# A change to a kernel

A Trainium2 kernel in raw Bass. Each change is traced through the code before it is run; then its result is given, and at the end why.

## The inputs

From the reference program:

~~~python
D_MODEL = 2048
BATCH = 1
SEQ = 256
DEPTH = 1
A_HEADS = 16
A_KV_HEADS = 4
A_HEAD_DIM = 64
A_GROUP = A_HEADS // A_KV_HEADS
WINDOW = 128
A_BLOCK = 128
A_Q_WIDTH = A_HEADS * A_HEAD_DIM
A_KV_WIDTH = A_KV_HEADS * A_HEAD_DIM
N_BUCKETS = 32
MAX_DISTANCE = 128
B_HEADS = 4
B_KEY_DIM = 128
B_VAL_DIM = 256
B_QK_WIDTH = B_HEADS * B_KEY_DIM
B_V_WIDTH = B_HEADS * B_VAL_DIM
B_GATE_RANK = 16
B_GATE_TAU = 16.0
B_CHUNK = 64
D_FF = -(-(8 * D_MODEL) // (3 * 256)) * 256
EPS = 1e-6
NEG_INF = -1e30
IN_SPLITS = (A_Q_WIDTH, A_KV_WIDTH, A_KV_WIDTH,
             B_QK_WIDTH, B_QK_WIDTH, B_V_WIDTH, B_GATE_RANK, B_V_WIDTH,
             D_MODEL, D_MODEL)
IN_WIDTH = sum(IN_SPLITS)
CHUNK = 64
Q_BLOCK = 128
CONV_WIDTH = 1024
CONV_K = 3
MLA_HEADS = 16
Q_LORA = 512
KV_LORA = 512
QK_NOPE = 128
QK_ROPE = 64
V_HEAD = 128
MLA_WIDTH = MLA_HEADS * V_HEAD
ROPE_THETA = 10000.0
MEM_TOKENS = 256
MEM_HEADS = 4
MEM_HEAD_DIM = 256
MEM_WIDTH = MEM_HEADS * MEM_HEAD_DIM
def setup_inputs(seed=0):
    out = dict(first_inputs(seed))
    for name, value in second_inputs(seed + 1).items():
        if name != "x":
            out[name + "_2"] = value
    return out
def setup_inputs(seed=0):
    import zlib
    import numpy as np
    out = dict(_drawn_inputs(seed))
    spreads = {}
    factors = {'norm_mix_g': 3.198,
     'sinks': 20.586,
     'b_gate': 3.283,
     'gla_norm_g': 7.158,
     'norm_ffn_g': 3.615,
     'norm_g_2': 4.453,
     'mla_q_norm_g_2': 39.067,
     'mla_kv_norm_g_2': 45.684,
     'mla_qn_nope_g_2': 40.134,
     'mla_qn_rope_g_2': 56.894,
     'mla_kn_nope_g_2': 42.416,
     'mla_kn_rope_g_2': 60.505,
     'mem_norm_g_2': 36.856,
     'mem_qn_g_2': 38.818,
     'mem_kn_g_2': 44.351}
    for name, (base, spread) in spreads.items():
        noise = np.random.default_rng([zlib.crc32(name.encode()), seed]).standard_normal(out[name].shape)
        drawn = base * np.exp(spread * noise) if base else spread * noise
        out[name] = __import__('jax').numpy.asarray(drawn.astype(out[name].dtype))
    for name, factor in factors.items():
        out[name] = (out[name] * factor).astype(out[name].dtype)
    return out
~~~

## The kernel

This version passes the check below. Parts that the changes do not touch are left out, as marked.

~~~python
from contextlib import ExitStack, contextmanager
import numpy as np
import concourse.bass as bass
from concourse import mybir
ALU = mybir.AluOpType
ACT = mybir.ActivationFunctionType
AX = mybir.AxisListType
F32 = mybir.dt.float32
F32R = mybir.dt.float32r
I32 = mybir.dt.int32
P = 128
S = 256
T = S // P
D = 2048
KT = D // P
CW = 512
# ... lines 17 to 55 left out
GRAN = 1024
RAW, SPL = 8, 4
BIASW = 384
BCOPY = 16
def shape_constants():
# ... lines 61 to 71 left out
    at, cols, o = {}, [], 0
    for name, a in parts.items():
        a = np.asarray(a, np.float32)
        at[name] = (o, a.shape[1])
        o += a.shape[1]
        cols.append(a)
    return at, np.ascontiguousarray(np.concatenate(cols, 1))
# ... lines 79 to 89 left out
class Count:
    def __init__(self):
        self.n, self.i, self.stride = 0, None, 0
    def at(self, k=0):
        v = self.n + k
        return v if self.i is None else v + self.i * self.stride
    def next(self, by=1):
        self.n += by
        return self.at()
    def rounds(self, size, k=0):
        v = (self.n + k) // size
        return v if self.i is None else v + self.i * (self.stride // size)
    def slot(self, size, k=0):
        assert self.stride % size == 0
        return (self.n + k) % size
# ... lines 105 to 108 left out
        for c, by in counts.items():
            c.i, c.stride = i, by
        yield i
        for c, by in counts.items():
            assert c.n - starts[c] == by, (c.n - starts[c], by)
    for c, by in counts.items():
        c.i, c.stride, c.n = None, 0, starts[c] + n * by
def need(eng, sem, value):
    if isinstance(value, int) and value <= 0:
        return
    eng.wait_ge(sem, value)
class Chunk:
    def __init__(self, name, x, x0, kts, per, w, weight, col, step=0):
        self.name, self.x, self.x0, self.kts, self.per, self.w = name, x, x0, kts, per, w
        self.stacked = name in STACKED
        self.weight, self.col, self.step = weight, col, step
        self.grans = kts // per
STACKED = ("glow", "kr")
def segments():
    def one(name, x, x0, kts, weight, col, w=CW, per=2):
        return (name, 1, [Chunk(name, x, x0, kts, per, w, weight, col)])
# ... lines 130 to 137 left out
    out += [one("glow", "A", 0, KT, "w_in", C1["glow"], w=RANK, per=16)]
# ... lines 139 to 153 left out
    out += [one("kr", "A", 0, KT, "w_in_2", C2["kr"], w=DR, per=8)]
    out += [one("ckv", "A", 0, KT, "w_in_2", C2["ckv"])]
    for h in range(2):
        for n in ("cg", "u", "bg", "cz"):
            out += [one(n, "A", 0, KT, "w_in_2", C2[n] + h * CW)]
    mla = []
    for k in range(4):
        mla += [Chunk("uq", "B", 8, 4, 2, 384, "w_uq_2", k * 384, 4 * 384), Chunk("ukv", "B", 12, 4, 2, CW, "w_ukv_2", k * CW, 4 * CW)]
        j = k // 2
        if k % 2 == 0:
            mla += [Chunk("mz", "A", 0, KT, 2, CW, "w_in_2", C2["mz"] + j * CW, 2 * CW)]
        else:
            mla += [Chunk("gc", "A", 0, KT, 2, CW, "w_in_2", C2["gc"] + j * CW, 2 * CW),
                    Chunk("conv_out", "B", 0, 8, 2, CW, "w_conv_out_2", j * CW, 2 * CW)]
    out += [("mla", 2, mla)]
    out += [one("gm", "A", 0, KT, "w_in_2", C2["gm"] + k * CW) for k in range(4)]
    out += [one("mla_out", "B", 0, KT, "w_mla_out_2", k * CW) for k in range(4)]
    out += [one("w_o", "A", 0, KT, "w_o_2", k * CW) for k in range(4)]
    return out
FIRST = ("ob", "gate_a", "gate_b")
GATED = {"ob": "silu", "gate_a": "sigmoid", "ge": "sigmoid", "mz": "silu", "gc": "sigmoid", "gm": "sigmoid"}
TIMES = ("proj_a",)
SECOND = ("ez", "ge", "cz", "mz", "gc", "gm")
# ... lines 177 to 182 stand in the diff
    ALL = [(c, k) for _, n, cs in SEG for k in range(n) for c in cs]
    with ExitStack() as ctx:
        def sb(name, shape, dt=F32):
            return ctx.enter_context(nc.sbuf_tensor(name, shape, dt))
        def sem(name):
            return ctx.enter_context(nc.semaphore(name))
        raw = sb("raw", [P, RAW, GRAN])
        w_hi = sb("w_hi", [P, SPL, GRAN], F32R)
        w_lo = sb("w_lo", [P, SPL, GRAN], F32R)
        w_hi32 = w_hi[:].bitcast(F32)
        XH = {n: sb(f"x_hi_{n}", [P, KT, S], F32R) for n in "AB"}
        XL = {n: sb(f"x_lo_{n}", [P, KT, S], F32R) for n in "AB"}
        xres = sb("xres", [P, T, D])
        stage = sb("stage", [P, 4, CW])
        work = sb("work", [P, 2048])
        etmp = sb("etmp", [P, T, CW])
        arena = sb("arena", [P, 54 * 256])
        cst = sb("cst", [P, CONST.shape[1]])
        gcol = sb("gcol", [P, NG])
        rope_g = sb("rope_g", [P, 2, DR])
        cs = sb("cs", [P, T, 2, 32])
# ... lines 204 to 267 left out
        squared = area(16, 8).rearrange("p (k t n) -> p k t n", k=2, t=T)
        ezs = area(32, 4).rearrange("p (t n) -> p t n", t=T)
        eq_squares = area(0, 4).rearrange("p (t n) -> p t n", t=T)
        eqT = area(36, 2).rearrange("p (k s) -> p k s", k=2)
        grow_first, grow = arena[0:GAINS[0][1], 0:P], arena[0:NG - GAINS[0][1], P:2 * P]
        x_squared = area(24, 16).rearrange("p (k t n) -> p k t n", k=4, t=T)
        turns_at = area(52, 0.75).rearrange("p (k n) -> p k n", k=3)
        r_one, r_one_half = sm[:, 64:66], sm[:, 66:68]
        r_final, r_two_half = sm[:, 108:110], sm[:, 112:114]
        r_half, r_square = sm[:, 114:116], sm[:, 116:118]
        r_mem, r_mem_half = sm[:, 118:120], sm[:, 120:122]
        r_two, r_two_square, r_two_square_half = sm[:, 122:124], sm[:, 124:126], sm[:, 126:128]
        def cols(x, k):
            return x[:, k] if len(x.shape) == 4 else x[:, :, k * CW:(k + 1) * CW]
        acc = [ctx.enter_context(nc.psum_tensor(f"acc{i}", [P, T, 512], F32)) for i in range(2)]
        bankt = ctx.enter_context(nc.psum_tensor("banks", [P, 4, 512], F32))
        landed = [sem(f"landed{i}") for i in range(RAW)]
        hi_done, lo_done = sem("hi_done"), sem("lo_done")
        w_used = sem("w_used")
        acc_free = [sem("acc_free0"), sem("acc_free1")]
        unit_src, unit_done, unit_free = sem("unit_src"), sem("unit_done"), sem("unit_free")
        act_req, act_done = sem("act_req"), sem("act_done")
        step = sem("step")
        astep = sem("astep")
        x_in = [sem(f"x_in{k}") for k in range(4)]
        c_in, g_in, small_in = sem("c_in"), sem("g_in"), sem("small_in")
        ident_in, first_gain_in = sem("ident_in"), sem("first_gain_in")
        b_in, b_row, b_ready = sem("b_in"), sem("b_row"), sem("b_ready")
        gla_in, mem_in, fin_in = sem("gla_in"), sem("mem_in"), sem("fin_in")
        squares_done = sem("squares_done")
        x_split, ff_split, part_done = sem("x_split"), sem("ff_split"), sem("part_done")
        scored = sem("scored")
        stored = sem("stored")
        out_ready = sem("out_ready")
        block = ctx.enter_context(nc.Block())
        def weight_src(c, g, i):
            w = ap[c.weight]
            col = c.col if c.step == 0 else c.col + i * c.step
            v = w.rearrange("(k p) n -> p k n", p=P)[:, g * c.per:(g + 1) * c.per, :]
            return v[:, :, bass.ds(col, c.w)]
        @block.sync
        def _(sp):
            def x_quarter(k):
                sp.dma_start(cols(xres, k), cols(ap["x"].rearrange("(t p) n -> p t n", p=P), k)).then_inc(x_in[k], 16)
            def constants():
                sp.dma_start(cst[:, P:], ap["const"][:, P:]).then_inc(c_in, 16)
                o = 0
                for nm, rows in GAINS[1:]:
                    sp.dma_start(grow[o:o + rows, :], ap[nm].rearrange("(r p) -> r p", p=P)).then_inc(g_in, 16)
                    o += rows
                sp.dma_start(onehot, ap["onehot"]).then_inc(b_in, 16)
                sp.dma_start(rel_b, ap["rel_bias"]).then_inc(b_in, 16)
                sp.dma_start(bmask, ap["bias_mask"]).then_inc(b_in, 16)
                sp.dma_start(sinks[:], ap["sinks"].rearrange("(a n) -> a n", a=1).to_broadcast([P, AH])).then_inc(small_in, 16)
                sp.dma_start(rope_g[:, 0, :], ap["mla_qn_rope_g_2"].rearrange("(a n) -> a n", a=1).to_broadcast([P, DR])).then_inc(small_in, 16)
# ... lines 323 to 329 stand in the diff
                    need(sp, lo_done, G.at(1 - RAW))
                    s = G.slot(RAW)
# ... lines 332 to 337 stand in the diff
                        constants()
                def body(i):
                    for c in chunks:
                        for g in range(c.grans):
                            granule(c.per * c.w, weight_src(c, g, i), c.per)
                if n <= 2:
                    for i in range(n):
                        body(i)
                else:
                    with engine_loop(sp, n, {G: sum(c.grans for c in chunks)}) as i:
                        body(i)
                if name == "kva":
                    sp.wait_ge(b_ready, 16)
                    for q in range(0, P, BCOPY):
                        shifted = bass.AP(scratch.tensor, P - 1 - q, [[BIASW, BCOPY], [P * (BIASW + 1), AH], [1, 2 * P]])
                        sp.dma_start(bias_t[q:q + BCOPY], shifted).then_inc(b_ready, 16)
            for k in range(3):
# ... lines 355 to 364 stand in the diff
            mm = pe.matmul
            def granule(c, g, bank, first_k=0, last_k=None):
                pe.wait_ge(lo_done, G.at(1))
                s = G.slot(SPL)
                per, w = c.per, c.w
                hi = w_hi[:, s, 0:per * w].rearrange("p (k n) -> p k n", k=per)
                lo = w_lo[:, s, 0:per * w].rearrange("p (k n) -> p k n", k=per)
                for k in range(per):
                    kt = g * per + k
                    for t in range(T):
                        xh = XH[c.x][:, c.x0 + kt, t * P:(t + 1) * P]
                        xl = XL[c.x][:, c.x0 + kt, t * P:(t + 1) * P]
                        o = acc[bank][:, t, 0:w]
                        mm(o, xh, hi[:, k, :], start=(kt == first_k), stop=False)
                        mm(o, xh, lo[:, k, :], start=False, stop=False)
                        last = mm(o, xl, hi[:, k, :], start=False, stop=(kt == (last_k or c.kts) - 1))
                last.then_inc(w_used, 1)
                G.n += 1
            def stacked(c):
                w = c.w
                o = acc[C.slot(2)][:, 0, 0:S]
                for g in range(c.grans):
                    pe.wait_ge(lo_done, G.at(1))
                    both = w_hi[:, G.slot(SPL), 0:2 * c.per * w].rearrange("p (k n) -> p k n", k=c.per)
                    for k in range(c.per):
                        kt = g * c.per + k
# ... lines 391 to 393 left out
                    G.n += 1
# ... lines 395 to 434 left out
            def unit(fill, taken=False):
                pe.wait_ge(unit_src, U.at(1))
                if taken:
                    pe.wait_ge(unit_free, U.at())
                need(pe, unit_free, U.at(-3))
                u = U.slot(4)
                last = fill(bankt[:, u, :], stage[:, u, :])
                last.then_inc(unit_done, 1)
                U.n += 1
# ... lines 444 to 456 left out
            def turn_from(v, c0):
                def fill(b, s):
                    for k in range(2):
                        for t in range(T):
                            last = tr(b[:, (2 * k + t) * P:(2 * k + t + 1) * P], v[:, t, c0 + k * P:c0 + (k + 1) * P])
                    return last
                return fill
            def turn_quarter(v):
                unit(turn_from(v, 0))
                unit(turn_from(v, 256))
            def with_turn(c, v, waits=()):
                need(pe, acc_free[C.slot(2)], C.rounds(2))
                for g in range(c.grans):
                    if g in waits:
                        activations()
                    if g == 2:
                        turn_quarter(v)
                    granule(c, g, C.slot(2))
                C.n += 1
            def product_and_turn(name, total, into):
                one(name)
                for k in range(3):
                    with_turn(next_one(name), cols(total, k))
                with_turn(next_one(into), cols(total, 3), (0, 2, 4, 6))
            def turn_x(k):
                pe.wait_ge(x_in[k], 16)
                turn_quarter(cols(xres, k))
# ... lines 484 to 490 stand in the diff
            for g in range(c.grans):
                activations()
                granule(c, g, C.slot(2))
                if g in (0, 2, 4):
                    turn_x(g // 2 + 1)
            C.n += 1
            pe.wait_ge(c_in, 16)
            pe.wait_ge(g_in, 16 * (len(GAINS) - 1))
            unit(lambda b, s: tr(b[:, 0:NG - GAINS[0][1]], grow))
            pe.wait_ge(b_in, 16 * 3)
            unit(lambda b, s: mm(b[0:AH, 0:BIASW], rel_b, onehot, start=True, stop=True))
            for name in ("qa", "kva"):
                one(name)
                for _ in range(4):
                    unit(lambda b, s: turn_four(b, s, 2))
            background("qb", "kb", "vb", "vb", "ob", "ob", "glow")
            back(2)
            for _ in range(2):
                unit(turn_four)
            back(1)
            for g in range(AKV):
                for b in range(T):
# ... lines 513 to 525 left out
                    for u in range(nblk // 4):
# ... lines 527 to 530 left out
                        unit(fill)
# ... lines 532 to 540 left out
                    unit(fill)
# ... lines 542 to 546 left out
            for t in range(T):
                unit(lambda bk, s, t=t: mm(bk, glT[0:2 * RANK, t * P:(t + 1) * P], w_up[0:2 * RANK, :], start=True, stop=True))
            back(3)
            for t in range(T):
                unit(lambda bk, s, t=t: mm(bk, con("tri"), loga[:, t, :], start=True, stop=True))
                unit(lambda bk, s, t=t: mm(bk, con("after"), loga[:, t, :], start=True, stop=True))
                back(2)
                unit(lambda bk, s, t=t: turn_four(bk, qb[:, t, :]))
                unit(turn_four)
# ... lines 556 to 562 left out
            unit(fill)
            back(1)
            for h in range(BH):
# ... lines 566 to 570 left out
                def products(ns, h=h):
                    def fill(bk, s):
                        for j, n in enumerate(ns):
# ... lines 574 to 587 left out
                unit(scores)
                unit(products((0, 2)))
                unit(products((1,)))
                back(3)
                unit(read_out)
                back(3)
                unit(turn_pair)
# ... lines 595 to 600 left out
            for k in range(3):
                with_turn(next_one("w_out"), cols(xres, k))
            with_turn(chunks[0], cols(xres, 3), (0, 2, 4, 6))
            chunk(chunks[1])
            def ffn_pair(mem=None):
                chunk(chunks[0])
                for _ in range(2):
                    unit(turn_pair)
                if mem is None:
                    chunk(chunks[1])
                else:
                    with_turn(chunks[1], cols(memx, mem))
# ... lines 613 to 616 left out
            def with_pairs(c, at):
                need(pe, acc_free[C.slot(2)], C.rounds(2))
                for g in range(c.grans):
                    if g == at:
                        unit(turn_pair)
                        unit(turn_pair)
# ... lines 623 to 631 left out
            def down_step(o, k, s, quarters, first, last):
                for t in range(T):
                    xh, xl = XH["B"][:, k, t * P:(t + 1) * P], XL["B"][:, k, t * P:(t + 1) * P]
                    for q in quarters:
                        hi, lo = w_hi[:, s, q * CW:(q + 1) * CW], w_lo[:, s, q * CW:(q + 1) * CW]
                        mm(o[q][t], xh, hi, start=first, stop=False)
                        mm(o[q][t], xh, lo, start=False, stop=False)
                        ins = mm(o[q][t], xl, hi, start=False, stop=last)
                return ins
            def down_pass(o, part):
                for j in range(FG):
                    FS.n += 1
                    pe.wait_ge(ff_split, FS.n)
                    if part and j in (2, 3):
                        turn_quarter(cols(xres, j - 2))
                    b = 4 * ((part * FG + j) % 2)
                    end = j == FG - 1
                    for k in range(2 if part and end else 4):
                        pe.wait_ge(lo_done, G.at(1))
                        down_step(o, b + k, G.slot(SPL), (0, 1), j == 0 and k == 0, end and k == 3).then_inc(w_used, 1)
                        G.n += 1
                if part:
                    pe.wait_ge(lo_done, G.at(2))
                    down_step(o, b + 2, G.slot(SPL), (0,), False, False)
                    down_step(o, b + 3, G.slot(SPL, 1), (0,), False, True).then_inc(part_done, 1)
                    for k in (2, 3):
                        down_step(o, b + k, G.slot(SPL), (1,), False, k == 3).then_inc(w_used, 1)
                        G.n += 1
# ... lines 660 to 663 left out
            down_pass([[acc[C.slot(2, q)][:, t, :] for t in range(T)] for q in range(2)], 1)
            C.n += 2
            def first_mem_gate(c):
                need(pe, acc_free[C.slot(2)], C.rounds(2))
                for g in range(c.grans):
                    if g in (0, 2, 4, 6):
                        activations()
                    if g in (2, 3):
                        turn_quarter(cols(xres, g))
                    granule(c, g, C.slot(2))
                C.n += 1
            for h2 in range(2):
# ... lines 676 to 682 left out
                for hh in range(2):
                    h = 2 * h2 + hh
                    unit(turn_pair)
# ... lines 686 to 693 left out
                    unit(fill)
# ... lines 695 to 699 left out
                    unit(fill)
# ... lines 701 to 707 left out
                    unit(fill)
                    back(1)
                    unit(turn_pair)
# ... lines 711 to 723 left out
            def with_pair(name, at, more=None, v=None):
                c = find(name)
                need(pe, acc_free[C.slot(2)], C.rounds(2))
                for g in range(c.grans):
                    if g == at:
                        if v is None:
                            unit(turn_pair)
                            unit(turn_pair)
                        else:
                            turn_quarter(v)
                        if more:
                            unit(more)
# ... lines 736 to 745 left out
            for g in range(c.grans):
                if g == 4:
                    unit(rope_key)
                    unit(turn_pair)
                    unit(turn_pair)
# ... lines 751 to 760 left out
            def mla_pair(ks, uq, ukv, *others, turn=False):
# ... lines 762 to 773 left out
                unit(fill)
                unit(fill)
                unit(lambda b, s: turn_four(b, s, 2))
# ... lines 777 to 783 left out
                for h, t, o in both:
                    rows = slice(h * DR, (h + 1) * DR)
# ... lines 786 to 791 left out
                for h in range(2):
# ... lines 793 to 796 left out
                    unit(fill)
# ... lines 798 to 804 left out
                                          kvv[:, k, h * DV:(h + 1) * DV], start=(k == 0), stop=(k == t))
                    return last
                unit(fill, taken=True)
            for k in range(4):
                o = 7 * (k % 2)
                mla_pair(MLA_BACK[0], *chunks[o:o + 3])
                mla_pair(MLA_BACK[1], *chunks[o + 3:o + 7], turn=(k == 0))
            background("gm", "gm", "gm")
            back(GM_FIRST)
            for j in range(KT // 4):
                turn_quarter(cols(silz, j))
                for k in GM_BACK[j]:
                    back(k)
            one("gm")
            activations()
            product_and_turn("mla_out", merged2, "w_o")
            for _ in range(2):
                one("w_o")
            c = next_one("w_o")
            first = c.grans - 2
            need(pe, acc_free[C.slot(2)], C.rounds(2))
# ... lines 826 to 838 stand in the diff
                last.then_inc(part_done, 1)
        class Walk:
            def __init__(self, eng):
                self.eng = eng
                self.G, self.E, self.C, self.U, self.R = Count(), Count(), Count(), Count(), Count()
                self.next, self.part = 0, 0
            def split_next(self, most=SPL):
                if self.next:
                    self.ahead(self.head(self.next - 1, None) - self.part)
                if self.next < len(ALL):
                    self.next, self.part = self.next + 1, 0
                    self.ahead(self.head(self.next - 1, most))
                else:
                    self.next += 1
            def head(self, k, most):
                c = ALL[k][0]
                return len(range(c.grans)[:most])
            def ahead(self, n):
                for _ in range(n):
                    if self.part == self.head(self.next - 1, None):
                        self.next, self.part = self.next + 1, 0
# ... lines 860 to 875 left out
            def back(self, k):
                n = min(SPL - self.lead, self.most)
                if len(self.finished) > 1 or (self.finished and self.behind and self.behind[0].grans < SPL):
# ... lines 879 to 891 left out
            def back_end(self):
# ... lines 893 to 895 left out
                if self.most:
                    while (self.next, self.part) != (self.after, self.head(self.after - 1, SPL)):
# ... lines 898 to 900 left out
            def slot(self, k=0):
                return stage[:, self.U.slot(4, k), :]
        @block.scalar
        def _(act):
# ... lines 905 to 910 left out
            def split(c):
                s, r, n = W.G.slot(SPL), W.G.slot(RAW), c.per * c.w
                act.wait_ge(landed[r], (W.G.rounds(RAW) + 1) * 16)
                need(act, w_used, W.G.at(1 - SPL))
                if c.stacked:
                    hi = w_hi[:, s, 0:2 * n].rearrange("p (k d n) -> p k d n", d=2, n=c.w)[:, :, 0, :]
                    ins = act.activation(hi, raw[:, r, 0:n].rearrange("p (k n) -> p k n", n=c.w), ACT.Copy)
                else:
                    ins = act.activation(w_hi[:, s, 0:n], raw[:, r, 0:n], ACT.Copy)
                ins.then_inc(hi_done, 1)
                W.G.n += 1
            W.split = split
            def split_unit(dst, kt, gain=None):
# ... lines 924 to 926 left out
                if gain is None:
# ... lines 928 to 938 left out
            def product_and_turn(dst, gain=None):
                for k in range(4):
                    plain()
                    W.some(1)
                    for p in range(2):
                        split_unit(dst, 4 * k + 2 * p, None if gain is None else gain + 4 * k + 2 * p)
# ... lines 945 to 949 left out
            def half_tanh(dst, c):
                a = acc[W.C.slot(2)]
                half = r_half if c.name == "ffn_gate" else r_two_half if c.name in SECOND else r_one_half
                assert half is not r_one_half or c.name in FIRST
# ... lines 954 to 969 left out
            def gated(*into):
                for dst in into or (None,):
                    W.split_next()
                    if dst is None:
# ... lines 974 to 982 left out
                    act.activation(x[:, o:o + w], x[:, o:o + w], ACT.Exp, bias=sm[:, 16 + h:17 + h],
                                          accum_out=sm[:, 24 + h:25 + h]).then_inc(act_done, 1)
                    W.R.next()
            def take(c):
                if GATED.get(c.name) == "silu":
                    evac_tanh(c)
                elif c.name in GATED:
                    evac_gate(places.pop(0), c)
                done_chunk(c)
            W.take = take
            places = [cols(merged1, k) for k in range(3)]
            skip_units(1)
            W.next, W.part = 1, 0
            W.ahead(1)
            for k, ahead in enumerate((2, 2, 2, 1)):
                for kt in (4 * k, 4 * k + 2):
                    split_unit("A", kt, GCOL["norm_mix_g"] + kt)
                W.ahead(ahead)
            def x_squares(ks):
                for k in ks:
                    for t in range(T):
# ... lines 1004 to 1009 stand in the diff
            skip_units(1)
            act.wait_ge(b_row, 1)
            copies = bass.AP(scratch.tensor, 0, [[P * (BIASW + 1), AH], [BIASW + 1, BCOPY], [1, BIASW]])
            act.dma_start(copies, bias_row.unsqueeze(1).to_broadcast([AH, BCOPY, BIASW])).then_inc(b_ready, 16)
            skip_units(1)
            plain()
            skip_units(4)
            plain()
            skip_units(4)
            W.background(7)
            W.back(2)
            skip_units(2)
            W.back(1)
            for g in range(AKV):
                for b in range(T):
                    W.back(SWA_BACK[g * T + b][0])
                    skip_units(2)
                    nk = (b + 1) * P
                    softmax(4, lambda h, nk=nk: (nk, h * nk))
                    act.wait_ge(act_req, W.R.at(1))
                    act.activation(sm[:, 32:36], sm[:, 28:32], ACT.Exp).then_inc(act_done, 1)
# ... lines 1031 to 1088 left out
            gated(cols(merged1, 3))
            plain()
            gated(*(cols(side1, k) for k in range(4)))
# ... lines 1092 to 1094 left out
            def ffn_pass(units=2, mem=None):
# ... lines 1096 to 1098 left out
                if mem is not None:
# ... lines 1100 to 1144 left out
            for k in (2, 3):
                for kt in (4 * k, 4 * k + 2):
                    split_unit("A", kt, GCOL["norm_final_g"] + kt)
                for t in range(T):
                    ins = act.activation(squared[:, k - 2, t, :], xres[:, t, k * CW:(k + 1) * CW], ACT.Square,
# ... lines 1150 to 1152 left out
            places += [cols(merged2, k) for k in range(4)]
            for h2 in range(2):
                gated()
                W.split_next(SPL - 1)
                act.wait_ge(w_used, W.E.at(this().grans))
                act.activation(eq_squares, acc[W.C.slot(2)][:], ACT.Square).then_inc(squares_done, 1)
# ... lines 1159 to 1161 left out
                for hh in range(2):
# ... lines 1163 to 1171 left out
                    for t in range(T):
                        o = slice(t * 256, (t + 1) * 256)
# ... lines 1174 to 1226 left out
            def mla_pair(i, pr):
# ... lines 1228 to 1230 left out
                a = acc[W.C.slot(2)]
# ... lines 1232 to 1240 left out
                kv4 = acc[W.C.slot(2)][:].rearrange("p t (h n) -> p t h n", h=2)
# ... lines 1242 to 1268 left out
            places += [cols(side3, k) for k in range(3)]
# ... lines 1270 to 1276 left out
            gated(cols(side3, 3))
# ... lines 1278 to 1280 left out
        def _(dve):
# ... lines 1282 to 1285 left out
            def split(c):
                s, r, n = W.G.slot(SPL), W.G.slot(RAW), c.per * c.w
                dve.wait_ge(hi_done, W.G.at(1))
                if c.stacked:
                    both = "p (k d n) -> p k d n"
                    ins = dve.tensor_tensor(w_hi[:, s, 0:2 * n].rearrange(both, d=2, n=c.w)[:, :, 1, :],
                                            raw[:, r, 0:n].rearrange("p (k n) -> p k n", n=c.w),
                                            w_hi32[:, s, 0:2 * n].rearrange(both, d=2, n=c.w)[:, :, 0, :], ALU.subtract)
                else:
                    ins = dve.tensor_tensor(w_lo[:, s, 0:n], raw[:, r, 0:n], w_hi32[:, s, 0:n], ALU.subtract)
                ins.then_inc(lo_done, 1)
                W.G.n += 1
# ... lines 1298 to 1302 left out
            TT, TS, STT, CP = dve.tensor_tensor, dve.tensor_scalar, dve.scalar_tensor_tensor, dve.tensor_copy
# ... lines 1304 to 1306 left out
            def rsqrt(n, dim):
# ... lines 1308 to 1312 left out
                for _ in range(3):
                    TT(q, y, y, ALU.mult).then_inc(step, 1)
                    dve.wait_ge(step, V.next())
                    STT(q, q, -0.5, ms, ALU.mult, ALU.mult).then_inc(step, 1)
                    dve.wait_ge(step, V.next())
                    STT(y, q, 1.5, y, ALU.add, ALU.mult).then_inc(step, 1)
# ... lines 1319 to 1345 left out
            def turn_and_split(dst, kt0, kts, gain, fill, back=()):
                n, lag = kts // 2, 2
                for p in range(n + lag):
# ... lines 1349 to 1354 left out
                    if p >= lag:
                        low_part(dst, kt0 + 2 * (p - lag), None if gain is None else gain + 2 * (p - lag), asked=not back)
# ... lines 1357 to 1359 left out
            def low_part(dst, kt, gain=None, asked=False):
# ... lines 1361 to 1365 left out
                hi, lo = XH[dst], XL[dst]
                if gain is None:
                    TT(lo[:, kt:kt + 2, :].rearrange("p k s -> p (k s)"), b,
                            hi[:, kt:kt + 2, :].rearrange("p k s -> p (k s)").bitcast(F32), ALU.subtract).then_inc(unit_free, 1)
                    dve.wait_ge(unit_free, W.U.next())
                else:
                    for k in range(2):
                        ins = STT(lo[:, kt + k, :], b[:, k * S:(k + 1) * S], gcol[:, gain + k:gain + k + 1],
                                  hi[:, kt + k, :].bitcast(F32), ALU.mult, ALU.subtract)
# ... lines 1375 to 1386 left out
            def turned_quarter(dst, k, gain=None, meanwhile=None):
# ... lines 1388 to 1394 left out
                for p in range(2):
                    kt = 4 * k + 2 * p
                    low_part(dst, kt, None if gain is None else gain + kt, asked=True)
                activations()
            def product_and_turn(dst, total, side):
                for k in range(4):
                    take_add_times(cols(total, k), cols(side, k))
# ... lines 1402 to 1404 left out
            def ask_tanh(c):
                dve.wait_ge(w_used, W.E.next(c.grans))
                a = acc[W.C.slot(2)]
# ... lines 1408 to 1412 left out
            def take_scaled(dst, by):
                W.split_next()
                dve.wait_ge(w_used, W.E.next(this().grans))
                a = acc[W.C.slot(2)]
# ... lines 1417 to 1430 left out
            def take_silu(dst, c=None):
                if c is None:
# ... lines 1433 to 1436 left out
                STT(dst, etmp[:], 1.0, a[:], ALU.add, ALU.mult).then_inc(acc_free[W.C.slot(2, -1)], 1)
                dve.wait_ge(acc_free[W.C.slot(2, -1)], W.C.rounds(2, 1))
            def take_times(dst):
                W.split_next()
                dve.wait_ge(w_used, W.E.next(this().grans))
                a = acc[W.C.slot(2)]
                W.C.next()
                wait_gate()
                STT(dst, dst, 1.0, a[:], ALU.add, ALU.mult).then_inc(acc_free[W.C.slot(2, -1)], 1)
                dve.wait_ge(acc_free[W.C.slot(2, -1)], W.C.rounds(2, 1))
            def take_add_times(dst, side):
                W.split_next()
                dve.wait_ge(w_used, W.E.next(this().grans))
                a = acc[W.C.slot(2)]
                W.C.next()
                wait_gate()
                STT(side, side, 1.0, a[:], ALU.add, ALU.mult).then_inc(acc_free[W.C.slot(2, -1)], 1)
# ... lines 1454 to 1456 left out
            def take_add(dst):
                W.split_next()
                dve.wait_ge(w_used, W.E.next(this().grans))
                a = acc[W.C.slot(2)]
                W.C.next()
                STT(dst, a[:], 0.5, dst, ALU.mult, ALU.add).then_inc(acc_free[W.C.slot(2, -1)], 1)
                dve.wait_ge(acc_free[W.C.slot(2, -1)], W.C.rounds(2, 1))
            def take(c):
# ... lines 1465 to 1469 left out
                a = acc[W.C.slot(2)]
                W.C.next()
                if c.name in GATED:
# ... lines 1473 to 1475 left out
                    STT(into, etmp[:], 1.0, a[:], ALU.add, ALU.mult).then_inc(acc_free[W.C.slot(2, -1)], 1)
                elif c.name == "conv_out":
                    side, total = into
                    wait_gate()
                    STT(side, side, 1.0, a[:], ALU.add, ALU.mult).then_inc(acc_free[W.C.slot(2, -1)], 1)
# ... lines 1481 to 1484 left out
                elif c.name in TIMES:
                    wait_gate()
                    STT(into, into, 1.0, a[:], ALU.add, ALU.mult).then_inc(acc_free[W.C.slot(2, -1)], 1)
# ... lines 1488 to 1505 left out
            for k, ahead in enumerate((2, 2, 2, 1)):
# ... lines 1507 to 1519 left out
            def take_queries():
                dve.wait_ge(w_used, W.E.next(this().grans))
                a = acc[W.C.slot(2)]
# ... lines 1523 to 1565 left out
            a = acc[W.C.slot(2)]
# ... lines 1567 to 1586 left out
            for g in range(AKV):
                for b in range(T):
# ... lines 1589 to 1634 left out
                    if (g, b) == (AKV - 1, T - 1):
# ... lines 1636 to 1638 left out
                        places += [cols(merged1, k) for k in range(3)]
# ... lines 1640 to 1653 left out
            for t in range(T):
                dve.wait_ge(unit_done, W.U.at(1))
                z = etmp[:, t, :]
                STT(z, W.bank(), r_one[:, t:t + 1], b_gate, ALU.mult, ALU.add).then_inc(unit_free, 1)
# ... lines 1658 to 1660 left out
                STT(gtmp[:, t, :], loga[:, t, :], -2.0, z, ALU.mult, ALU.add).then_inc(step, 1)
# ... lines 1662 to 1671 left out
            for t in range(T):
# ... lines 1673 to 1680 left out
                STT(qb[:, t, :], qb[:, t, :], float(BK) ** -0.5, gtmp[:, 0, :], ALU.mult, ALU.mult).then_inc(unit_free, 1)
# ... lines 1682 to 1709 left out
            for t in range(T):
                gated_ob = ob[:, t, :].rearrange("p (h n) -> p h n", h=BH)
                ins = STT(gated_ob, gated_ob, r_one_half[:, t:t + 1], gla_g.unsqueeze(1).to_broadcast([P, BH, BV]), ALU.mult, ALU.mult)
            ins.then_inc(step, 1)
            dve.wait_ge(step, V.next())
            for h in range(BH):
# ... lines 1716 to 1729 left out
                STT(state[:, 1, :], state[:, 0, :], dec[:, h * 4 + 1:h * 4 + 2], odd[:, 0:BV], ALU.mult, ALU.add).then_inc(step, 1)
                dve.wait_ge(step, V.next())
                STT(state[:, 2, :], state[:, 1, :], dec[:, h * 4 + 2:h * 4 + 3], even[:, BV:2 * BV], ALU.mult, ALU.add).then_inc(unit_free, 2)
# ... lines 1733 to 1742 left out
                for t in range(T):
                    ins = STT(s[:, t, :], W.bank()[:, t * BV:(t + 1) * BV], sm[:, 2 + t:3 + t], ob[:, t, h * BV:(h + 1) * BV],
# ... lines 1745 to 1757 left out
            take_times(cols(merged1, 3))
# ... lines 1759 to 1761 left out
            for k in range(4):
                take_add(cols(xres, k))
                turned_quarter("B", k, GCOL["norm_ffn_g"], meanwhile=lambda: row_part(xres, k))
# ... lines 1765 to 1776 left out
            def ffn_pass(i, first=False, mem=None):
                if mem is not None:
# ... lines 1779 to 1783 left out
                if mem is not None:
# ... lines 1785 to 1790 left out
                a = acc[W.C.slot(2)]
                W.C.next()
                for t in range(T):
                    ins = STT(hid[:, t, :], a[:, t, :], r_square[:, t:t + 1], hid[:, t, :], ALU.mult, ALU.mult)
                ins.then_inc(acc_free[W.C.slot(2, -1)], 1)
                dve.wait_ge(acc_free[W.C.slot(2, -1)], W.C.rounds(2, 1))
                if mem is not None:
# ... lines 1798 to 1803 left out
                if mem is not None:
# ... lines 1805 to 1818 left out
            for k, (shift, add) in enumerate(((0.0, 0.0), (0.25, TWO_PI / 4))):
# ... lines 1820 to 1823 left out
                STT(tmp, turns, -c1, ang, ALU.mult, ALU.add).then_inc(step, 1)
                dve.wait_ge(step, V.next())
                STT(tmp, turns, -c2, tmp, ALU.mult, ALU.add).then_inc(step, 1)
                dve.wait_ge(step, V.next())
                STT(tmp, turns, -c3, tmp, ALU.mult, ALU.add).then_inc(step, 1)
# ... lines 1829 to 1883 left out
            take_scaled(cols(memv, 0), r_mem_half)
            def hidden_split(j, meanwhile=None):
                if j >= 2:
                    dve.wait_ge(w_used, W.G.at(-4))
                ask_high()
                if meanwhile is not None:
# ... lines 1890 to 1897 left out
            def square_parts(k):
                g = fin_g[:, k * CW:(k + 1) * CW]
                for t in range(T):
                    v = xres[:, t, k * CW:(k + 1) * CW]
# ... lines 1902 to 1907 left out
            take_scaled(cols(memv, 1), r_mem_half)
# ... lines 1909 to 1914 left out
            for t in range(T):
                x = xres[:, t, 0:2 * CW].rearrange("p (q n) -> p q n", q=2)
# ... lines 1917 to 1934 left out
            def add_part(k):
                a = acc[W.C.slot(2)]
                W.C.next()
                TT(cols(xres, k), a[:], cols(xres, k), ALU.add).then_inc(acc_free[W.C.slot(2, -1)], 1)
# ... lines 1939 to 1943 left out
            dve.wait_ge(part_done, 1)
# ... lines 1945 to 1985 left out
            for h2 in range(2):
                if h2 == 0:
                    W.ahead(SPL - 1)
# ... lines 1989 to 1991 left out
                W.split_next(SPL - 1)
                W.E.next(this().grans)
                a = acc[W.C.slot(2)]
# ... lines 1995 to 2015 left out
                for hh in range(2):
# ... lines 2017 to 2047 left out
                    for t in range(T):
                        ins = STT(ns[:, t, :], b[:, t * 256:(t + 1) * 256], sm[:, 24 + t:25 + t], ezs[:, t, hh * ED:(hh + 1) * ED],
# ... lines 2050 to 2059 left out
            for k in range(4):
                take_times(cols(merged2, k))
                for t in range(T):
                    v = xres[:, t, k * CW:(k + 1) * CW]
                    ins = STT(v, v, r_final[:, t:t + 1], fin_g[:, k * CW:(k + 1) * CW], ALU.mult, ALU.mult)
# ... lines 2065 to 2082 left out
            def conv_half(h):
# ... lines 2084 to 2089 left out
                a = acc[W.C.slot(2)]
# ... lines 2091 to 2100 left out
                for j in range(CONVK):
                    for kt in range(4):
# ... lines 2103 to 2106 left out
                        else:
                            ins = STT(y, v, gcol[:, g:g + 1], y, ALU.mult, ALU.add)
# ... lines 2109 to 2117 left out
                STT(etmp[:], etmp[:], 1.0, a[:], ALU.add, ALU.mult).then_inc(acc_free[W.C.slot(2, -1)], 1)
# ... lines 2119 to 2154 left out
            a = acc[W.C.slot(2)]
# ... lines 2156 to 2174 left out
            for t in range(T):
                STT(kr[:, t, :], kr[:, t, :], sm[:, 2 + t:3 + t], rope_g[:, 1, :], ALU.mult, ALU.mult).then_inc(step, 1)
# ... lines 2177 to 2183 left out
            W.ahead(SPL - 1)
            dve.wait_ge(w_used, W.E.next(latent_key.grans))
            a = acc[W.C.slot(2)]
# ... lines 2187 to 2206 left out
            def mla_pair(i, pr, uq, ukv, *others):
# ... lines 2208 to 2226 left out
                gate, total = cols(silz, j), cols(merged2, j)
# ... lines 2228 to 2234 left out
                for u, (x, n, o) in enumerate(((q4[:, :, :, 0:DN], DN, 12), (kx, DN, 20), (rotated, DR, 16))):
# ... lines 2236 to 2243 left out
                for h in range(2):
                    dve.wait_ge(unit_done, W.U.at(1))
                    o = h * 384
                    STT(work[:, o:o + 384], W.bank()[:, 0:384], MLA_SCALE, mask3.rearrange("p k n -> p (k n)"), ALU.mult, ALU.add).then_inc(unit_free, 1)
# ... lines 2248 to 2263 left out
                for t in range(T):
                    for h in range(2):
                        o = (pr % 2) * 256 + h * DV
                        z = silz[:, j, t, o:o + DV]
                        ins = STT(z, b[:, t * 256 + h * DV:t * 256 + (h + 1) * DV], sm[:, 24 + 2 * h + t:25 + 2 * h + t], z, ALU.mult, ALU.mult)
                ins.then_inc(unit_free, 1)
                dve.wait_ge(unit_free, W.U.next())
            for i in range(2):
                for k in range(2):
                    mla_pair(i, 2 * k, *mla_cc[7 * k:7 * k + 3])
                    mla_pair(i, 2 * k + 1, *mla_cc[7 * k + 3:7 * k + 7])
            W.background(3)
            for p in range(KT // 2):
                dve.sem_inc(unit_src, 1)
                SRC.n += 1
            W.back(GM_FIRST)
            for j in range(KT // 4):
                for k in GM_BACK[j]:
                    W.back(k)
                for p in range(2):
                    low_part("B", 4 * j + 2 * p)
            activations()
            W.back_end()
            take_sigmoid()
            product_and_turn("A", merged2, side3)
            for k in range(3):
                take_add(cols(xres, k))
# ... lines 2291 to 2300 stand in the diff
def kernel(**inputs):
    import concourse.bacc as _bacc
    from concourse.bass_utils import run_bass_kernel_spmd as _run
    nc = _bacc.Bacc("TRN2", target_bir_lowering=False, num_devices=1, dynamic_dma_scratch_size=1024)
    arrays, ap = {}, {}
    given = {n: np.ascontiguousarray(a) for n, a in inputs.items()}
    for n, a in given.items():
        given[n] = a.reshape(-1) if n in _FLAT else a if a.ndim == 2 and n == "rel_bias" else a.reshape(a.shape[-2:])
    given.update(const=CONST, onehot=ONEHOT, bias_mask=BIAS_MASK)
    for n, a in given.items():
        arrays[f"in_{n}_dram"] = a
        ap[n] = nc.dram_tensor(f"in_{n}_dram", a.shape, mybir.dt.from_np(a.dtype), kind="ExternalInput").ap()
    out = nc.dram_tensor("out_0_dram", (S, D), F32, kind="ExternalOutput").ap()
    scratch = nc.dram_tensor("bias_rows", (AH, P * (BIASW + 1)), F32, kind="Internal").ap()
    build(nc, ap, out, scratch)
    r = _run(nc, [arrays], core_ids=[0])
    return r.results[0]["out_0_dram"].reshape(1, S, D)
~~~

## The check

Each version is built for the chip and then run in the instruction-level simulator with its race detector on. The run must end, and the outputs must be finite and agree with the reference within bounds. A version can fail by a data race, a semaphore race, a deadlock, NaN or inf, wrong values, a read of memory that it has not written, or a refusal by the build. The simulator fills memory that was never written with NaN and refuses most reads of bytes that still belong to an earlier tile. The race detector takes semaphore waits and drains, with what follows from them, as order. Queue order serves between TensorE's matmuls and transposes, except in the row-tile case below; on another engine it does not order a compute instruction's write after an earlier compute instruction's read, whatever the distance. It also counts as data races, when nothing orders them, two engines on one PSUM bank and 32-partition quadrant, reads included; two matmuls from different row tiles of one tiling mode into one bank and quadrant; and two Pool instructions in which different Q7 cores both read or both write the same 16 partitions, the cores being counted from each operand's start partition. A wait on an engine's compute instruction covers its earlier compute instructions. Most reads of SBUF or PSUM bytes last written under another tensor's name are refused, padding included.

## Change 1, to the kernel above

~~~diff
--- before.py
+++ after.py
@@ -177,6 +177,7 @@
 FG = FT // 4
 GM_FIRST, GM_BACK = 3, ((3, 3), (3, 3), (3, 2), (2, 2))
 MLA_BACK = ((3, 2, 2, 1), (4, 3, 3, 2))
+LAST = ((0, 0, 512), (1, 0, 256), (1, 256, 256))
 SWA_BACK = [(3, 2, 1)] * (AKV * T - 1) + [(3, 1, 2)]
 def build(nc, ap, out, scratch):
     SEG = segments()
@@ -323,7 +324,10 @@
                 sp.dma_start(rope_g[:, 1, :], ap["mla_kn_rope_g_2"].rearrange("(a n) -> a n", a=1).to_broadcast([P, DR])).then_inc(small_in, 16)
                 for t in range(T):
                     sp.dma_start(posi[:, t:t + 1], ap["positions_2"].rearrange("(t p a) -> t p a", p=P, a=1)[t]).then_inc(small_in, 16)
-            x_quarter(0)
+            def x_eighth(k):
+                o = slice(k * CW // 2, (k + 1) * CW // 2)
+                sp.dma_start(xres[:, :, o], ap["x"].rearrange("(t p) n -> p t n", p=P)[:, :, o]).then_inc(x_in[0], 16)
+            x_eighth(0)
             G = Count()
             for name, n, chunks in SEG:
                 def granule(dst_size, src, shape):
@@ -332,6 +336,8 @@
                     dst = raw[:, s, 0:dst_size].rearrange("p (k n) -> p k n", k=shape)
                     sp.dma_start(dst, src).then_inc(landed[s], 16)
                     G.n += 1
+                    if G.i is None and G.n == 1:
+                        x_eighth(1)
                     if G.i is None and G.n in (2, 4, 6):
                         x_quarter(G.n // 2)
                     if G.i is None and G.n == RAW:
@@ -355,10 +361,11 @@
                 sp.wait_ge(out_ready, k + 1)
                 sp.dma_start(out.rearrange("(t p) n -> p t n", p=P)[:, :, k * CW:(k + 1) * CW],
                              xres[:, :, k * CW:(k + 1) * CW]).then_inc(stored, 16)
-            for t in range(T):
-                sp.wait_ge(out_ready, 4 + t)
-                sp.dma_start(out[t * P:(t + 1) * P, 3 * CW:], xres[:, t, 3 * CW:]).then_inc(stored, 16)
-            sp.wait_ge(stored, 16 * 5)
+            for k, (t, at, n) in enumerate(LAST):
+                o = slice(3 * CW + at, 3 * CW + at + n)
+                sp.wait_ge(out_ready, 4 + k)
+                sp.dma_start(out[t * P:(t + 1) * P, o], xres[:, t, o]).then_inc(stored, 16)
+            sp.wait_ge(stored, 16 * (3 + len(LAST)))
         @block.tensor
         def _(pe):
             G, C, U, XS = Count(), Count(), Count(), Count()
@@ -484,7 +491,9 @@
             pe.wait_ge(ident_in, 16)
             pe.wait_ge(first_gain_in, 16)
             unit(lambda b, s: tr(b[:, 0:GAINS[0][1]], grow_first))
-            turn_x(0)
+            for p in range(2):
+                pe.wait_ge(x_in[0], 16 * (p + 1))
+                unit(turn_from(cols(xres, 0), p * 256))
             c = next_one("qa")
             for _ in range(16):
                 tr(acc[1][:, 0, 0:P], ident)
@@ -826,13 +835,13 @@
             for g in range(first):
                 granule(c, g, C.slot(2))
             pe.wait_ge(lo_done, G.at(2))
-            for t in range(T):
+            for t, at, n in LAST:
                 for g in range(2):
-                    hi, lo = (w[:, G.slot(SPL, g), :].rearrange("p (k n) -> p k n", k=c.per) for w in (w_hi, w_lo))
+                    hi, lo = (w[:, G.slot(SPL, g), :].rearrange("p (k n) -> p k n", k=c.per)[:, :, at:at + n] for w in (w_hi, w_lo))
                     for k in range(c.per):
                         kt = (first + g) * c.per + k
                         xh, xl = XH[c.x][:, kt, t * P:(t + 1) * P], XL[c.x][:, kt, t * P:(t + 1) * P]
-                        o = acc[C.slot(2)][:, t, :]
+                        o = acc[C.slot(2)][:, t, at:at + n]
                         mm(o, xh, hi[:, k, :], start=False, stop=False)
                         mm(o, xh, lo[:, k, :], start=False, stop=False)
                         last = mm(o, xl, hi[:, k, :], start=False, stop=(kt == KT - 1))
@@ -1004,6 +1013,7 @@
                         ins = act.activation(x_squared[:, k, t, :], xres[:, t, k * CW:(k + 1) * CW], ACT.Square,
                                              accum_out=sm[:, 4 + 4 * t + k:5 + 4 * t + k])
                 return ins
+            act.wait_ge(x_in[0], 16 * 2)
             x_squares((0, 1))
             plain()
             x_squares((2, 3)).then_inc(squares_done, 1)
@@ -2291,10 +2301,10 @@
                 tell(out_ready)
             W.split_next()
             a = acc[W.C.slot(2)]
-            for t in range(T):
-                dve.wait_ge(part_done, 2 + t)
-                v = xres[:, t, 3 * CW:]
-                STT(v, a[:, t, :], 0.5, v, ALU.mult, ALU.add).then_inc(out_ready, 1)
+            for k, (t, at, n) in enumerate(LAST):
+                dve.wait_ge(part_done, 2 + k)
+                v = xres[:, t, 3 * CW + at:3 * CW + at + n]
+                STT(v, a[:, t, at:at + n], 0.5, v, ALU.mult, ALU.add).then_inc(out_ready, 1)
 _FLAT = ("norm_mix_g", "sinks", "b_gate", "gla_norm_g", "norm_ffn_g", "norm_final_g", "norm_g_2", "conv_w_2",
          "mla_q_norm_g_2", "mla_kv_norm_g_2", "mla_qn_nope_g_2", "mla_qn_rope_g_2", "mla_kn_nope_g_2", "mla_kn_rope_g_2",
          "mem_norm_g_2", "mem_qn_g_2", "mem_kn_g_2", "positions_2")
~~~

### Trace

1. Hunks in order.
 - `LAST` is added: pieces (0, 0, 512), (1, 0, 256), (1, 256, 256).
 - SP: `x_quarter(0)` becomes `x_eighth(0)` before the weights. `x_eighth(1)` follows granule 0. Both increment `x_in[0]` by 16 and write `xres` columns 0:256 and 256:512.
 - SP tail: three output DMAs replace two, waiting on `out_ready` 4, 5, 6. The last wait is `16 * (3 + len(LAST))`.
 - PE start: `turn_x(0)` becomes two units, after `x_in[0]` at 16 and at 32.
 - PE tail: the last `w_o` granules run by piece of `LAST`, into `acc[...][:, t, at:at+n]`, each ending in `part_done`.
 - ACT: a wait for `x_in[0]` at 32 before `x_squares((0, 1))`.
 - DVE tail: three `STT`s, after `part_done` 2, 3, 4, each incrementing `out_ready`.

2. Slices. `x_eighth(0)` has `o = slice(0, 256)` and `x_eighth(1)` has `slice(256, 512)`. Together they cover what `cols(xres, 0)` covers, columns 0:512 for both t. The DRAM side takes the same `o` after `(t p) n -> p t n`, so the shapes agree at [128, 2, 256]. The bytes are disjoint, and no element is named twice.

3. When is `x_eighth(1)` issued? In the first trip of `granule`, G.n is 0, so `need(sp, lo_done, G.at(1 - RAW))` has value -7 and emits no wait. Granule 0 is issued on `landed[0]`, `G.n += 1` gives 1, and `if G.i is None and G.n == 1:` issues `x_eighth(1)`. The first segment is issued outside a runtime loop if its n is at most 2. `x_quarter` at G.n 2, 4, 6 relies on the same `G.i is None` condition. Thus SP waits for nothing between `x_eighth(0)` and `x_eighth(1)`: both can be in flight at once, with `x_in[0]` as their common semaphore.

4. What can meet PE's first wait? For p = 0 it is `pe.wait_ge(x_in[0], 16 * (p + 1))`, that is 16, and then `unit(turn_from(cols(xres, 0), p * 256))` reads columns 0:256. Is 16 reachable only through `x_eighth(0)`? The Trainium skill's DMA page says that each participating SDMA engine posts its own +1, that completion is not FIFO per issuing engine, and that two DMAs in flight on one semaphore can fill each other's count. Both transfers have 128 partitions outermost, so k is 16. With 15 increments from the first and 1 from the second, the semaphore shows 16 while one engine's partitions of columns 0:256 have not landed. Taken as whole increments of 16, either DMA can satisfy the wait too. The 4 KiB-per-t granule between them is no barrier. No line makes SP wait for the first eighth before it issues the second. This is a wait that different increments can meet, present on every schedule, since the second DMA's issue is not held back by PE's wait.

5. Does an earlier wait on PE cover it? PE waits `ident_in`, `first_gain_in` and the needs inside `unit`. None of those is incremented by `x_eighth(0)`. If the wait is met wrongly, the transposes also read `xres` bytes still being written, or NaN. That follows from the same fault.

6. The second wait, 32, is the total of both increments (16 + 16). No other line adds to `x_in[0]`, because `x_quarter` now runs only with k = 1, 2, 3. So 32 covers both. ACT's added `act.wait_ge(x_in[0], 16 * 2)` is likewise a total. Quarters 1 to 3 keep their own semaphores and `turn_x`.

7. Unit count at the start. `turn_x(0)` called `turn_quarter`, which is two units with `turn_from(v, 0)` and `turn_from(v, 256)`. The replacement is two units at p * 256 = 0 and 256. Each unit still takes one slot of four, so `unit_src`, `unit_done` and `unit_free` counts hold.

8. PE tail, by hand. The operand is `rearrange(...)[:, :, at:at + n]`; `hi[:, k, :]` is [128, n] and matches the output width: 512, 256, 256. `first` is grans - 2 = 6 with per = 2, so kt runs 12 to 15 and stop falls at 15. All start flags are False, and the earlier granules have already opened the full 512 columns of both t, so the accumulation continues correctly for each column half. Each piece does one `part_done`. An earlier `part_done` in `down_pass` makes 1, so the pieces give 2, 3, 4, matching `2 + k`.

9. PSUM banks at the tail. `acc{i}` is [P, T, 512] F32, 2 KiB per t, so each t is one bank; the two acc tensors and `banks` fill eight. Piece 0 is bank t = 0, and pieces 1 and 2 are both bank t = 1. After piece 1, `part_done` reaches 3 and DVE runs `STT(v, a[:, t, at:at + n], ...)` on columns 0:256 of bank t = 1. PE goes directly to piece 2, with no wait, writing columns 256:512 of that bank. Is there an ordering line? DVE's wait orders its read after piece 1 only, and nothing on PE waits for `out_ready` or `acc_free`. The PSUM page says disjoint columns in one bank and quadrant still collide between TensorE writes and VectorE reads. This is a second real fault, a data race by bank conflict. Before the change the two pieces lay in different banks, so the overlap was clean.

10. Output tail. `out_ready` is told three times for k = 0 to 2, then reaches 4, 5, 6 by DVE, and SP waits for the same numbers. Stores: three plus three is 6 times 16 = 96, and only the total of `stored` is awaited. DRAM slices cover columns 1536:2048 for both t exactly once. No fault here.

11. Weighing. There are two faults. The earlier is PE's wait for 16 on `x_in[0]`, shared by two unordered DMAs in flight, at the very start of the run. The later is the bank conflict on the t = 1 half of acc in the last `w_o` chunk, at the very end. Both are there on every schedule. The first is met long before the second, and it is a matter of which increment meets the wait. The forecast is a semaphore race at `x_in[0]`. Should the detector take two DMAs of one queue as finishing in order, the bank conflict would still be a fault of this version.

Verdict before the run: it fails with a semaphore race (chance of passing: 4 in 100).

### Result

The version failed with a semaphore race.

~~~text
SemaphoreRace: PE (I-1585) waits for semaphore $120 x_in0 >= 16, which can be met by SP (I-52) (incremented it to 16) and also by SP (I-54) (incremented it to 32): on hardware the wait may pass after either.
~~~

## Trying a fix

Step 4 found the reported race: `x_in0` reaches 16 by SP's I-52, likely `x_eighth(0)`, or I-54, likely `x_eighth(1)`, so each eighth needs its own semaphore. Step 9 found the tail's bank conflict, where piece 2 must wait until DVE has told `out_ready` 5.

~~~diff
--- before.py
+++ after.py
@@ -291,5 +291,5 @@
         step = sem("step")
         astep = sem("astep")
-        x_in = [sem(f"x_in{k}") for k in range(4)]
+        x_in = [sem(f"x_in{k}") for k in range(5)]
         c_in, g_in, small_in = sem("c_in"), sem("g_in"), sem("small_in")
         ident_in, first_gain_in = sem("ident_in"), sem("first_gain_in")
@@ -327,5 +327,5 @@
             def x_eighth(k):
                 o = slice(k * CW // 2, (k + 1) * CW // 2)
-                sp.dma_start(xres[:, :, o], ap["x"].rearrange("(t p) n -> p t n", p=P)[:, :, o]).then_inc(x_in[0], 16)
+                sp.dma_start(xres[:, :, o], ap["x"].rearrange("(t p) n -> p t n", p=P)[:, :, o]).then_inc(x_in[4 * k], 16)
             x_eighth(0)
             G = Count()
@@ -493,5 +493,5 @@
             unit(lambda b, s: tr(b[:, 0:GAINS[0][1]], grow_first))
             for p in range(2):
-                pe.wait_ge(x_in[0], 16 * (p + 1))
+                pe.wait_ge(x_in[4 * p], 16)
                 unit(turn_from(cols(xres, 0), p * 256))
             c = next_one("qa")
@@ -837,4 +837,6 @@
             pe.wait_ge(lo_done, G.at(2))
             for t, at, n in LAST:
+                if at:
+                    pe.wait_ge(out_ready, 5)
                 for g in range(2):
                     hi, lo = (w[:, G.slot(SPL, g), :].rearrange("p (k n) -> p k n", k=c.per)[:, :, at:at + n] for w in (w_hi, w_lo))
@@ -1014,5 +1016,6 @@
                                              accum_out=sm[:, 4 + 4 * t + k:5 + 4 * t + k])
                 return ins
-            act.wait_ge(x_in[0], 16 * 2)
+            act.wait_ge(x_in[0], 16)
+            act.wait_ge(x_in[4], 16)
             x_squares((0, 1))
             plain()
~~~

Each eighth is now the only increment of its semaphore, so a count of 16 means its own data. One semaphore is added. At the tail `out_ready` 5 comes from DVE's read of piece 1, which needs only `part_done` 3, posted before PE's wait, so no cycle arises and bank t = 1 is never shared. What remains is a left-out line that uses `x_in[0]` or an unseen fault elsewhere; both look unlikely. Chance of passing: 88 in 100.

The patched version stopped with an error in the simulator.

~~~text
RuntimeError: I-14497: start=False matmul into acc0 outside an open accumulation group in that PSUM bank (none started, already stopped, or the data belongs to another group): missing start=True?
~~~

### A second try, on top of the first

The run reports no semaphore race, so the first fault appears gone; its patch fell short on the tail, where another rule now shows. I-14497, a `start=False` matmul into `acc0`, found no open group in its bank. It is likely piece 2's first matmul. The granules up to `first` open one group per bank t. For t = 1, piece 1, columns 0:256, ends with `stop=(kt == KT - 1)` at kt = 15, which closes that bank's group; piece 2 then writes columns 256:512 of the same bank with `start=False`. The change's column split of the matmuls set this off. Bank t = 1 here holds one group for both halves, which needs one stop, after which both halves may be read. Holding back the first stop would leave DVE reading an open group, so PE again finishes each t at full width, while DVE and SP keep the three pieces. `part_done` then ends at 3, and `2 + t` names each bank.

~~~diff
--- before.py
+++ after.py
@@ -836,13 +836,11 @@
                 granule(c, g, C.slot(2))
             pe.wait_ge(lo_done, G.at(2))
-            for t, at, n in LAST:
-                if at:
-                    pe.wait_ge(out_ready, 5)
+            for t in range(T):
                 for g in range(2):
-                    hi, lo = (w[:, G.slot(SPL, g), :].rearrange("p (k n) -> p k n", k=c.per)[:, :, at:at + n] for w in (w_hi, w_lo))
+                    hi, lo = (w[:, G.slot(SPL, g), :].rearrange("p (k n) -> p k n", k=c.per) for w in (w_hi, w_lo))
                     for k in range(c.per):
                         kt = (first + g) * c.per + k
                         xh, xl = XH[c.x][:, kt, t * P:(t + 1) * P], XL[c.x][:, kt, t * P:(t + 1) * P]
-                        o = acc[C.slot(2)][:, t, at:at + n]
+                        o = acc[C.slot(2)][:, t, :]
                         mm(o, xh, hi[:, k, :], start=False, stop=False)
                         mm(o, xh, lo[:, k, :], start=False, stop=False)
@@ -2306,5 +2304,5 @@
             a = acc[W.C.slot(2)]
             for k, (t, at, n) in enumerate(LAST):
-                dve.wait_ge(part_done, 2 + k)
+                dve.wait_ge(part_done, 2 + t)
                 v = xres[:, t, 3 * CW + at:3 * CW + at + n]
                 STT(v, a[:, t, at:at + n], 0.5, v, ALU.mult, ALU.add).then_inc(out_ready, 1)
~~~

PE's tail is again that of the passing kernel: one stop per bank, then one `part_done`. DVE reads bank t = 1 twice, both after `part_done` 3, when PE writes it no more. `out_ready` still reaches 4, 5, 6 for three disjoint stores, and `stored` still totals 96. The wait of PE on `out_ready` goes, so no cycle can form. The remaining risk is that I-14497 lies elsewhere, which its high number makes unlikely. Chance of passing: 93 in 100.

The patched version passed the check.

The pass bears out a semaphore per eighth and a full-width tail on PE; the patched version was not run on a chip. The patch cures the reported fault. It gives up the column split of PE's last matmuls, so DVE can no longer take half of t = 1 while PE fills the other, an overlap that was itself the bank conflict of step 9. The x split and the three stores stay. "Holding back the first stop" was rejected untried, and a synchronised read within an open group is allowed on hardware.

## Why change 1 failed

Two DMAs in flight on one semaphore can fill each other's count, as the Trainium skill's DMA page states and the check enforces. On a chip the wait may pass while part of columns 0:256 has not landed, and PE then transposes stale bytes. Before the change `x_quarter(0)` was one DMA with `x_in[0]` to itself.

The first try's run showed a second rule, which comes from the simulator: a matmul with `start=False` written like those of this tail needs an accumulation group that is still open in its PSUM bank, and piece 1's stop on some of the bank's columns ended it. The original tail had one stop per bank, on that bank's last matmul. A chip would likely not be harmed by the early stop: the skill's PSUM page says that setting `last_mm` has no observable effect on hardware.

The trace in hindsight. The forecast was right. Step 4 decided it, with step 3 showing that nothing holds the second DMA back. One detail in step 4 is false: "4 KiB-per-t granule" should be a weight granule without a t axis, at most `GRAN` = 1024 fp32, 4 KiB per partition. The argument does not use it.

Step 8 saw that stop falls at kt = 15 in each piece, yet held that "the accumulation continues correctly for each column half". The check refuses it: piece 1's stop comes before piece 2's matmuls in the same bank.

Step 9's bank conflict was reported by no run. The first run stopped before it, the first try ordered PE after DVE there, and the patched version has one bank per `part_done` at the tail. The result settles step 11's doubt about DMAs of one queue: the check does not take them as finishing in order.

To carry over. When one DMA is split into two that keep its semaphore, check every wait for less than the total: if both can be in flight, either may meet it. Give each its own semaphore, wait for the total, or issue the second only after a wait for the first. When matmuls are split by columns within one PSUM bank, check also where the stop falls.
